# A change to a kernel

A Trainium2 kernel in raw Bass. Each change is traced through the code before it is run; then its result is given, and at the end why.

## The inputs

From the reference program:

~~~python
D_MODEL = 2048
BATCH = 1
SEQ = 256
DEPTH = 1
CTX_LEN = 256
GRID_W = 64
MIX_W = 2 * D_MODEL
SSD_W = MIX_W // 2
SSD_HEADS = 32
SSD_HEAD_DIM = SSD_W // SSD_HEADS
SSD_GROUPS = 8
SSD_STATE = 128
SSD_CHUNK = 128
CONV_W = 5
MLP_W = MIX_W - SSD_W
MLP_GROUPS = 16
MLP_GROUP_DIM = MLP_W // MLP_GROUPS
MLP_CHUNK = 128
GN = SSD_GROUPS * SSD_STATE
XBC_W = SSD_W + 2 * GN
DT_W = 2 * SSD_HEADS
IN_W = XBC_W + DT_W + SSD_W + 3 * MLP_W
EPS = 1e-6
DEPTH_2 = 2
N_EVEN = (DEPTH_2 + 1) // 2
N_ODD = DEPTH_2 // 2
A_HEAD_DIM = 64
A_HEADS = D_MODEL // 128
A_KV_HEADS = A_HEADS // 8
A_WIDTH = A_HEADS * A_HEAD_DIM
A_KV_WIDTH = A_KV_HEADS * A_HEAD_DIM
WINDOW = 128
A_BLOCK = 128
ROPE_THETA = 10000.0
B_HEAD_DIM = 128
B_HEADS = (D_MODEL // 2) // B_HEAD_DIM
B_WIDTH = B_HEADS * B_HEAD_DIM
B_CHUNK = 16
LB_FLOOR = 1e-30
C_HEAD_DIM = 128
C_HEADS = D_MODEL // C_HEAD_DIM
C_WIDTH = C_HEADS * C_HEAD_DIM
C_BLOCK = 128
EVEN_IN = sum(EVEN_SPLITS)
EVEN_MIX = A_WIDTH + B_WIDTH
def setup_inputs(seed=0):
    out = dict(first_inputs(seed))
    for name, value in second_inputs(seed + 1).items():
        if name != "x":
            out[name + "_2"] = value
    return out
def setup_inputs(seed=0):
    import zlib
    import numpy as np
    out = dict(_drawn_inputs(seed))
    spreads = {}
    factors = {'ctx': 4.622,
     'c_ctx': 4.426,
     'b_ada': 4.169,
     'g_post': 3.173,
     'conv_b': 8.0,
     'd_skip': 5.058,
     'g_ssd': 4.526,
     'g_v': 8.0,
     'b_s': 5.33,
     'g_mlp': 4.696,
     'ln_even_2': 4.652,
     'q_norm_a_2': 8.0,
     'k_norm_a_2': 8.0,
     'sinks_a_2': 7.825,
     'g_norm_b_2': 7.903,
     'ln_odd_2': 5.619}
    for name, (base, spread) in spreads.items():
        noise = np.random.default_rng([zlib.crc32(name.encode()), seed]).standard_normal(out[name].shape)
        drawn = base * np.exp(spread * noise) if base else spread * noise
        out[name] = __import__('jax').numpy.asarray(drawn.astype(out[name].dtype))
    for name, factor in factors.items():
        out[name] = (out[name] * factor).astype(out[name].dtype)
    return out
~~~

## The kernel

This version passes the check below. Parts that the changes do not touch are left out, as marked.

~~~python
import numpy as np
import concourse.bass as bass
from concourse import mybir
from contextlib import ExitStack
F32 = mybir.dt.float32
F32R = mybir.dt.float32r
ALU = mybir.AluOpType
ACT = mybir.ActivationFunctionType
AX = mybir.AxisListType
P = 128
D = 2048
KT = D // P
SEQ = 256
NT = SEQ // P
EPS = 1e-6
NCOL = 512
UPC = 8
GPC = 4
GRID_W, ROWS = 64, 4
SSD_W, HEADS, HD, GROUPS, STATE = 2048, 32, 64, 8, 128
# ... lines 21 to 97 left out
for _m in range(16):
    _at = len([x for x in PREFIX[:PREFIX.index(("w", 0, _m))] if x[0] in ("ada", "w")])
    LOADS.insert(_at - (4 if _m < 14 else 0), ("w", 0, _m))
VEC_AT = 14
def ada_slot(n):
# ... lines 103 to 108 stand in the diff
def pair_of(ph, j):
    return (j + PAIR0.get(ph, 0)) % 2
def banks_of(ph, mode, j):
    if mode == "wide":
        return [0, 1, 2, 3]
    if mode == "half":
        return [0, 1]
    if mode == "pair":
# ... lines 117 to 139 left out
def two_blocks_kernel(nc, ins, out):
    chunk0, c = {}, 0
    before, told = {}, {}
    uses, tells = [0] * 4, [0] * 4
    for name, n, mode, _ in PHASES:
        chunk0[name] = c
# ... lines 146 to 172 left out
    HHI = at("h_hi", 48, [P, 2, KT, SEQ], F32R)
    HLO = at("h_lo", 80, [P, 2, KT, SEQ], F32R)
# ... lines 175 to 181 left out
    STAT = at("stat", kb, [P, 64]); kb += 0.25
# ... lines 183 to 200 left out
    XH = at("x_h", 128, [P, NT, SSD_W])
# ... lines 202 to 206 left out
    XC = at("x_ctx", 185, [P, NT, 512])
# ... lines 208 to 211 left out
    V = at("v", 64, [P, NT, D])
# ... lines 213 to 216 left out
    Y = at("y", 64, [P, NT, D])
# ... lines 218 to 227 left out
    X1 = at("x1", 144, [P, NT, D])
    O = at("o", 64, [P, NT, D])
    XR = at("x_again", 96, [P, NT, D])
# ... lines 231 to 276 left out
    SB = [nc.alloc_psum_tensor(f"side{b}", [P, 512], F32) for b in range(4)]
    ctx = ExitStack()
    with ctx:
        def sem(name):
            return ctx.enter_context(nc.semaphore(name))
        con_in, vec_in, x_in, bc_in = sem("con_in"), sem("vec_in"), sem("x_in"), sem("bc_in")
# ... lines 283 to 286 left out
        hi_ready, lo_ready, unit_used = sem("hi_ready"), sem("lo_ready"), sem("unit_used")
# ... lines 288 to 294 left out
        z_ok, conv_ok, silu_ok, t_done, t_free = sem("z_ok"), sem("conv_ok"), sem("silu_ok"), sem("t_done"), sem("t_free")
# ... lines 296 to 302 left out
        t_ok, gate_ok, gate_free, tsq_ok, tstd_ok, tn_ok, h_turned, h_hi, h_lo = (sem(n) for n in (
            "t_ok", "gate_ok", "gate_free", "tsq_ok", "tstd_ok", "tn_ok", "h_turned", "h_hi", "h_lo"))
        yg_ok, ysq_ok, ystd_ok, yn_ok = (sem(n) for n in (
            "yg_ok", "ysq_ok", "ystd_ok", "yn_ok"))
        gg_done, gg_ok, osq_ok, o_ok, ostd_ok, x_ok = (sem(n) for n in (
# ... lines 308 to 320 left out
        y2_lo, aw_ok = sem("y2_lo"), sem("aw_ok")
        qk_ok, cv_ok, n3_ok, z_done, ab_ok, spm_ok, sum_done, w3_ok, oc_done, oc_ok = (sem(n) for n in (
            "qk_ok", "cv_ok", "n3_ok", "z_done", "ab_ok", "spm_ok", "sum_done", "w3_ok", "oc_done", "oc_ok"))
        stored = sem("stored")
        rows_in = [sem(f"rows_in{x}") for x in range(2)]
        def full(eng, ph, j, b, i=0, step=1):
            if b == banks_of(ph, mode_of[ph], j)[-1]:
                last = 2 * UPC - 1 if ph == "B0" else (chunk0[ph] + j + 1) * UPC
                eng.wait_ge(unit_used, last if isinstance(i, int) and i == 0 else i * (step * UPC) + last)
            else:
                eng.wait_ge(acc_done[b], told[ph, j][b] + 1 + i)
        block = ctx.enter_context(nc.Block())
        class Seq:
            def __init__(self, eng, s):
                self.eng, self.s, self.n, self.loop = eng, s, 0, None
            def __call__(self, ins):
# ... lines 337 to 339 left out
                self.eng.wait_ge(self.s, at_)
# ... lines 341 to 354 left out
        def vec_load(eng, tiles, t0, names, signal):
            for t, rows in enumerate(tiles, t0):
                for n, k in rows:
# ... lines 358 to 361 left out
                        src = src[0:128] if n == "conv_w0" else src[128:160]
                    else:
                        a = dram[n]
                        while len(a.shape) > 1 and a.shape[0] == 1:
                            a = a[0]
# ... lines 367 to 376 stand in the diff
                if not last:
                    one(c + 1, u, nn)
                if UPC + u in mid:
                    mid[UPC + u]()
            evict()
        @block.sync
        def _(sp):
            sp.dma_start(CON[:, 0:P], dram["const_a"][:, 0:P]).then_inc(con_in, 16)
            sp.dma_start(XIN[:, 0], dram["x"][0].rearrange("(t p) d -> p t d", p=P)).then_inc(x_in, 16)
            sp.dma_start(XIN[:, 1], dram["ctx"][0].rearrange("(t p) d -> p t d", p=P)).then_inc(ctx_in, 16)
            for kind, e, u in LOADS:
                if kind == "ada":
                    n = AW4 * e + u
                    if n == 9:
                        sp.wait_ge(turned, KT)
                    elif 6 <= n < 9:
                        sp.wait_ge(ada_used, n - 2)
                    elif n >= 12:
                        sp.wait_ge(ada_used, n - 5)
# ... lines 396 to 399 left out
                else:
                    k = u // 2 * 2
                    if u >= 4:
                        sp.wait_ge(lo_ready, u - 3)
                    if u % 2:
                        for o, col, n in ((0, SSD_W + NCOL, 256), (256, XBC_W, 64)):
                            sp.dma_start(RAW[:, u % 4, :, o:o + n], w_of["w_in"][:, k:k + 2, col:col + n]).then_inc(raw_in[u % 4], 16)
                    else:
                        sp.dma_start(RAW[:, u % 4], w_of["w_in"][:, k:k + 2, SSD_W:SSD_W + NCOL]).then_inc(raw_in[u % 4], 16)
            def load(ph, c, j, src, col, n, kt0=0, side=None):
                if not isinstance(c, int):
                    col = sp.snap(col)
                for u in range(UPC):
                    sp.wait_ge(lo_ready, c * UPC + u - 3)
# ... lines 414 to 432 left out
            sp.wait_ge(bg_ok, 4)
            sp.dma_start(WS[:], dram["w_s"][0].rearrange("g q k -> q g k")).then_inc(ws_in, 16)
            sp.wait_ge(st_done, 8)
            sp.dma_start(GV[:], dram["g_v"][0].partition_broadcast(P)).then_inc(gv_in, 16)
# ... lines 437 to 441 left out
            cO = chunk0["O1"]
            load("O1", cO, 0, "w_out", 0, NCOL, kt0=KT)
            def gate_load(b):
                for n in range(32):
                    if GATE_BEAT[n] == b:
                        if n >= 3:
                            sp.wait_ge(gate_used, n - 2)
# ... lines 449 to 451 left out
            sp.wait_ge(h_turned, 8)
            for j in range(1, 8):
                if j == 2:
                    sp.dma_start(XR[:], dram["x"][0].rearrange("(t p) d -> p t d", p=P)).then_inc(x_in, 16)
# ... lines 456 to 458 left out
            for name, at_, n in (("q_norm_a_2", 0, 64), ("k_norm_a_2", 64, 64), ("sinks_a_2", 128, 16)):
                sp.dma_start(NB[:, at_:at_ + n], dram[name][0].partition_broadcast(P)).then_inc(nb_in, 16)
            sp.dma_start(GNC[:], dram["g_norm_b_2"].rearrange("o p -> p o")).then_inc(nb_in, 16)
            sp.wait_ge(x_ok, 8)
            sp.dma_start(HM[:], dram["const_b"].rearrange("p (l q) -> p l q", l=8)).then_inc(hm_in, 16)
# ... lines 464 to 470 left out
            for j in range(4):
                load("O2", j + chunk0["O2"], 0, "w_out_even_2", j * NCOL, NCOL, kt0=8)
            C3 = chunk0["CQ0"]
            for q in range(4):
                for x in range(3):
# ... lines 476 to 491 stand in the diff
                done = []
                if mode in ("wide", "half", "pair"):
                    bank = SB[1:3] if mode == "pair" else ACC
                    for b in range(4 if mode == "wide" else 2):
                        for kk in range(2):
                            kt = 2 * u + kk
                            w = (WHI[:, s, kk, b * P:(b + 1) * P], WLO[:, s, kk, b * P:(b + 1) * P])
                            h = (HHI[:, :, kt, :], HLO[:, :, kt, :])
# ... lines 500 to 503 left out
                    if mode == "pair":
# ... lines 505 to 510 left out
                        done = [(0, o)]
                elif mode == "feat":
                    for b4 in range(4):
                        b = 2 * pair + b4 // 2
                        for kk in range(2):
                            kt = 2 * u + kk
                            w = (WHI[:, s, kk, b4 * P:(b4 + 1) * P], WLO[:, s, kk, b4 * P:(b4 + 1) * P])
                            h = (HHI[:, 0, kt, :], HLO[:, 0, kt, :])
                            for m, (l, r) in enumerate(passes(w, h)):
                                o = nc.tensor.matmul(ACC[b][:, (b4 % 2) * SEQ:(b4 % 2 + 1) * SEQ], l, r,
                                                     start=first and kk == 0 and m == 0 and b4 % 2 == 0,
                                                     stop=last and kk == 1 and m == 2, skip_group_check=True)
# ... lines 523 to 529 stand in the diff
                            h = tuple(H[:, kt, t * P:(t + 1) * P] for H in left(kt0))
                            w = (WHI[:, s, kk, 0:n], WLO[:, s, kk, 0:n])
                            for m, (l, r) in enumerate(passes(h, w)):
                                o = nc.tensor.matmul(ACC[b][:, 0:n], l, r, start=first and kk == 0 and m == 0,
# ... lines 534 to 548 stand in the diff
                            if n or not isinstance(i, int):
                                pe.wait_ge(acc_free[b], i + n)
                    lastu = last and u == UPC - 1
                    if u in ahead:
                        ahead[u]()
                    done = unit(ph, c, u, pair, first and u == 0, lastu, kt0, mode, turn)
# ... lines 555 to 560 stand in the diff
                pe.wait_ge(vec_in, 16 * 12)
                pe.wait_ge(vec_ok, 1)
                for t, r in enumerate(VEC_ROWS):
                    o = nc.tensor.transpose(SB[0][:, t * P:t * P + r], VR[0:r, t, :], con("ident", r)[:, 0:r])
                o.then_inc(vec_turned, 1)
            pe.wait_ge(sc_ok, 3)
# ... lines 567 to 580 left out
            def turn(kt):
# ... lines 582 to 589 left out
            for pos, (kind, r, u) in enumerate(PREFIX):
# ... lines 591 to 596 left out
                else:
                    if u == 0:
                        pe.wait_ge(xt_act, KT // 2)
                        pe.wait_ge(xt_dve, KT // 2)
# ... lines 601 to 603 left out
                    done = unit("BD" if u % 2 else "B0", 0, u // 2, 0, u < 2, u >= 14, m=u)
                    done[-1][1].then_inc(unit_used, 1)
                if pos == VEC_AT:
                    turn_vec()
            def turn_ctx_b(k, cb):
                n = 4 * k + cb
                pe.wait_ge(silu_ok, n + 1)
                if n >= 4:
                    pe.wait_ge(t_free, n - 3)
# ... lines 613 to 618 left out
                o.then_inc(t_done, 1)
            def turn_x(n, cb):
                pe.wait_ge(silu_ok, n + 1)
                pe.wait_ge(t_free, n - 3)
# ... lines 623 to 625 left out
                o.then_inc(t_done, 1)
# ... lines 627 to 729 left out
            cV, cU, cM, cS, cO = (chunk0[n] for n in ("V", "U", "M", "S", "O1"))
# ... lines 731 to 743 left out
            def gate_sum(q):
                pe.wait_ge(gate_used, q * 8 + 8)
                if q == 0:
                    pe.wait_ge(h_lo, 32)
                for k in range(4):
                    o = nc.tensor.matmul(SB[q][:, k:k + 1], GAC[:, k * P:(k + 1) * P], con("one")[:, 0:1],
                                         start=True, stop=True)
# ... lines 751 to 757 left out
            def turn_half(src, ok, n_ok, x, k0, prior):
                b = x % 4
                pe.wait_ge(ok, n_ok)
                if x >= 4:
                    pe.wait_ge(h_lo, 16 * k0 + 2 * (x - 3))
                else:
                    pe.wait_ge(prior[0], prior[1])
                for k in range(2):
                    for t in range(NT):
                        kt = 2 * x + k
                        o = nc.tensor.transpose(SB[b][:, k * SEQ + t * P:k * SEQ + (t + 1) * P], src[:, t, kt * P:(kt + 1) * P], con("ident"))
                o.then_inc(h_turned, 1)
            def gate_beats(j):
                def beat(b):
                    for q in range(4):
                        if b == GSUM_BEAT[q]:
                            gate_sum(q)
                        if b == GSUM_BEAT[q] + 3:
                            gate_rows(q)
                return {u: (lambda u=u: beat(8 * j + u)) for u in range(UPC)}
            chunk("S", cS + 2, 2, hooks={7: lambda: turn_half(T, tn_ok, 2, 0, 0, (y_ok, 8))})
            hk = {u: (lambda u=u: turn_half(T, tn_ok, 2, u + 1, 0, (y_ok, 8))) for u in range(7)}
# ... lines 780 to 797 stand in the diff
                        turn_head(L, x)
                    pe.wait_ge(h_lo, 16 * (L + 2) + 2 * u + 2)
                chunk(ph, c, 0, ahead={u: (lambda u=u: ahead(u)) for u in range(UPC)})
            def rstd_rows(L):
                pe.wait_ge(rstd_ok, L + 1)
                pe.wait_ge(h_lo, 16 * (L + 3))
# ... lines 804 to 807 left out
            def att_level(hb, l):
                n = hb * 9 + l
                if l == 0:
                    pe.wait_ge(ki_ok, hb + 1)
                    pe.wait_ge(bq_ok, hb + 1)
                    pe.wait_ge(h_lo, 48)
# ... lines 814 to 917 left out
            C2 = chunk0["BF0"]
# ... lines 919 to 925 left out
            chunk("O2", C2 + cc, 0, kt0=1, turn=8, hooks=beats2(cc),
                  ahead={u: (lambda u=u: pe.wait_ge(y2_lo, 2 * u + 2)) for u in range(UPC)})
            for j in range(1, 4):
                chunk("O2", C2 + cc + j, j, kt0=1, turn=8,
                      hooks={u + 1: (lambda u=u: turn_head(1, u)) for u in range(6)} if j == 3 else {})
            def stick_scores(h):
                pe.wait_ge(qk_ok, 4 * (h // 4) + 4)
                pe.wait_ge(h_lo, 64)
# ... lines 934 to 979 left out
            C3 = chunk0["CQ0"]
            beats3 = lambda cc: {u: (lambda u=u: side3(8 * cc + u)) for u in range(UPC)}
            head_chunk(1, "CQ0", C3, {3: (6, 7)})
            chunk("CK0", C3 + 1, 0, hooks={1: lambda: rstd_rows(1)})
            chunk("CV0", C3 + 2, 0)
            for j in range(9):
                chunk("CR", C3 + 3 + j, j, mode="tok" if j % 3 == 2 else "feat", hooks=beats3(3 + j))
            for j in range(4):
                chunk("CG", C3 + 12 + j, j, hooks=beats3(12 + j))
# ... lines 989 to 995 stand in the diff
            def hi(c, u, n):
                act.wait_ge(raw_in[u % 4], (c * 2 + (u // 4 + 1)) * 16 + (u % 2) * 64)
                if not (isinstance(c, int) and c * UPC + u < 4):
                    act.wait_ge(unit_used, c * UPC + (u - 3))
                act.copy(WHI[:, u % 4, :, 0:n], RAW[:, u % 4, :, 0:n]).then_inc(hi_ready, 1)
# ... lines 1001 to 1004 left out
            act.copy(SC[:, :, 0:2], VT[:, 0, 0:32].rearrange("p (s k) -> p k s", s=2)).then_inc(sc_ok, 1)
            def vec_out():
# ... lines 1007 to 1011 left out
                act.copy(VT[:, 3, 0:rest[3]], SB[0][:, 3 * P:3 * P + rest[3]]).then_inc(vec_ok, 1)
                act.copy(IDR[:], con("ident"))
            def xt_out(kt):
                act.wait_ge(turned, kt + 1)
                act.copy(XT[:, :, kt, :], ACC[kt % 4][:].rearrange("p (a t) -> p a t", a=2)).then_inc(xt_act, 1)
            def squares_in(t):
                act.wait_ge(ctx_in if t >= 2 else x_in, 16)
                if t:
                    act.wait_ge(nsq_ok, t)
                act.activation(JUNK[:], XIN[:, t // 2, t % 2, :], ACT.Square, accum_out=STAT[:, t:t + 1]).then_inc(nsq_ok, 1)
            def root_in():
                act.wait_ge(nrt_ok, 1)
                act.activation(STAT[:, 8:12], STAT[:, 4:8], ACT.Sqrt).then_inc(nrt_ok, 1)
            def norm_last():
                act.wait_ge(rec_ok, 1)
                act.activation(XIN[:, 1, 1, :], XIN[:, 1, 1, :], ACT.Copy, scale=STAT[:, 15:16]).then_inc(xn_ok, 1)
# ... lines 1028 to 1037 left out
            def z_out(z, bank):
                act.copy(grid(z)[:, :, 2:2 + GRID_W], rows(bank))
                act.copy(z[:, ZX + 2:ZX + 2 + SEQ], bank[:, SEQ:]).then_inc(z_ok, 1)
            def evict_pair():
                act.wait_ge(unit_used, 2 * UPC)
                for b in range(2):
                    z_out(ZB2[:, b, :], SB[1 + b])
                act.copy(DTC[:], SB[0][0:64, :]).then_inc(dtc_ok, 1)
            def evict_wide(n, c, i=0, ph="B0", j=0):
                for b in banks_of(ph, mode_of[ph], j):
# ... lines 1048 to 1050 left out
                    if not (isinstance(n, int) and n < 12):
                        act.wait_ge(t_done, n + b - 3)
# ... lines 1053 to 1055 left out
            def evict_feat(n, ph, j):
                for b4 in range(4):
# ... lines 1058 to 1060 left out
                    if n == 24:
                        act.wait_ge(t_done, n + b4 - 3)
                    act.copy(grid(ZB[:, b4])[:, :, 2:2 + GRID_W], rows(ACC[b][:, (b4 % 2) * SEQ:(b4 % 2 + 1) * SEQ])).then_inc(z_ok, 1)
# ... lines 1064 to 1071 left out
            def silu_x(n, cb):
                act.wait_ge(conv_ok, n + 1)
                act.activation(rows(ZB[:, cb, ZX + 2:ZX + 2 + SEQ]), grid(CV[:, cb])[:, :, 0:GRID_W], ACT.Silu)
                act.activation(CV[:, cb, ZX:], CV[:, cb, ZX:], ACT.Silu).then_inc(silu_ok, 1)
# ... lines 1076 to 1087 left out
            def cum_out():
                act.wait_ge(cums_done, 1)
                s = SB[2][:, 0:128].rearrange("p (t h) -> p t h", t=NT)
                act.copy(ACS[:, 0], s).then_inc(cums_ok, 1)
# ... lines 1092 to 1098 left out
                act.dma_start(acs_dram.rearrange("d h q -> (d h) q"), ART[:]).then_inc(stored, 16)
            def states_out(k):
                act.wait_ge(st_done, k * 2 + 1)
                for d in range(2):
                    act.wait_ge(st_done, k * 2 + d + 1)
                    act.copy(ST[:, d, bass.ds(k * 512, 512)], SB[d][:]).then_inc(st_free, 1)
            H = lambda f, *a: (lambda: f(*a))
            def first_hi(m):
                act.wait_ge(raw_in[m % 4], (m // 4 + 1) * (32 if m % 2 else 16))
                if m >= 4:
                    act.wait_ge(unit_used, m - 3)
                n = 320 if m % 2 else NCOL
                act.copy(WHI[:, m % 4, :, 0:n], RAW[:, m % 4, :, 0:n]).then_inc(hi_ready, 1)
# ... lines 1112 to 1132 left out
            X0, C0 = chunk0["X"], chunk0["C"]
            mid = {4 + cb: H(silu_b, 1, cb) for cb in range(4)}
            mid[3] = lambda: (dt_exp(), silu_b(0, 3))
            split_steps(act, hi, "X", X0, 0, mid, H(evict_wide, 8, X0, 0, "X", 0))
            split_steps(act, hi, "X", X0 + 1, 1, {3: cum_out, **{4 + cb: H(silu_x, 8 + cb, cb) for cb in range(4)}},
                        H(evict_wide, 12, X0 + 1, 0, "X", 1))
            with act.Fori(0, 2) as i:
# ... lines 1140 to 1146 stand in the diff
            mid[3] = H(states_out, 3)
            split_steps(act, hi, "C", C0 + 1, 1, mid, H(evict_feat, 28, "C", 1))
            def acc_wait(ph, j, b, i=0):
                full(act, ph, j, b, i, 2)
            def v_out(j):
                for t in range(NT):
# ... lines 1153 to 1155 left out
                    act.activation(ACC[b][:], ACC[b][:], ACT.Square,
                                   accum_out=STAT[:, 16 + 4 * t + j:17 + 4 * t + j]).then_inc(v_ok, 1)
                    act.wait_ge(v_ok, 2 * j + t + 1)
                    act.sem_inc(acc_free[b], 1)
            def v_std():
                act.wait_ge(vstd_ok, 1)
                act.activation(STAT[:, 26:28], STAT[:, 24:26], ACT.Sqrt).then_inc(vstd_ok, 1)
# ... lines 1163 to 1169 left out
            def cb_out(g):
                act.wait_ge(cb_done, g + 1)
                act.copy(CBS[:], SB[2][:].rearrange("p (k q) -> p k q", k=NT)).then_inc(cbs_ok, 1)
            def rows_load(g, x):
                if isinstance(g, int) and g == 0:
                    act.wait_ge(stored, 16)
# ... lines 1176 to 1207 left out
            cV, cU, cM, cS, cO = (chunk0[n] for n in ("V", "U", "M", "S", "O1"))
# ... lines 1209 to 1223 left out
            def squares(src, ok, n_ok, col, done_, n_prev=0):
                act.wait_ge(ok, n_ok)
                for t in range(NT):
                    for q in range(4):
                        if n_prev + 4 * t + q:
                            act.wait_ge(done_, n_prev + 4 * t + q)
                        act.activation(DUMP[:], src[:, t, q * NCOL:(q + 1) * NCOL], ACT.Square,
                                       accum_out=STAT[:, col + 4 * t + q:col + 4 * t + q + 1]).then_inc(done_, 1)
            def root(s, c):
                act.wait_ge(s, 1)
                act.activation(STAT[:, c + 2:c + 4], STAT[:, c:c + 2], ACT.Sqrt).then_inc(s, 1)
            def sqrt_table():
                act.activation(STAT[:, 62:63], STAT[:, 42:43], ACT.Sqrt)
            def gate_row_out(b):
                act.wait_ge(gg_done, b + 1)
                act.copy(GG[:, b * NCOL:(b + 1) * NCOL], SB[b][:]).then_inc(gg_ok, 1)
            def half_hi(dst, gname, x, k0):
                act.wait_ge(h_turned, 8 * k0 + x + 1)
                for k in range(2):
                    kt = 2 * x + k
                    act.activation(dst[:, kt, :], SB[x % 4][:, k * SEQ:(k + 1) * SEQ], ACT.Copy,
                                   scale=vec(gname, kt)).then_inc(h_hi, 1)
            def y_squares(j):
                act.wait_ge(yg_ok, 2 * j + 2)
                for t in range(NT):
                    if j or t:
                        act.wait_ge(ysq_ok, 2 * j + t)
                    act.activation(DUMP[:], Y[:, t, j * NCOL:(j + 1) * NCOL], ACT.Square,
                                   accum_out=STAT[:, 44 + 4 * t + j:45 + 4 * t + j]).then_inc(ysq_ok, 1)
# ... lines 1253 to 1257 left out
            mid[9] = H(half_hi, GHI, "g_mlp", 6, 0)
            mid[10] = lambda: (half_hi(GHI, "g_mlp", 7, 0), y_squares(1), y_squares(2))
            split_steps(act, hi, "S", cS + 3, 3, mid, H(gate_out, "S", 3, 0, 14))
            sqrt_table()
            hi(cO, 3, NCOL)
            y_squares(3)
            hi(cO, 4, NCOL)
# ... lines 1265 to 1279 stand in the diff
                    if r or t:
                        act.wait_ge(osq_ok, 2 * r + t)
                    act.activation(DUMP[:], ACC[b][:], ACT.Square,
                                   accum_out=STAT[:, 16 + 4 * t + r:17 + 4 * t + r]).then_inc(osq_ok, 1)
            def gate_beats(j):
                return {s: H(gate_row_out, q) for q in range(4)
                        for s in range(3, 11) if 8 * j + s == GSUM_BEAT[q] + 8}
            for r in range(4):
                if r:
# ... lines 1289 to 1307 stand in the diff
                first_half(x)
            hi(C2, 4, NCOL)
            first_half(4)
            first_half(5)
            hi(C2, 5, NCOL)
            first_half(6)
            first_half(7)
# ... lines 1315 to 1340 left out
            def att_wide(hb):
                n = hb * 9 + 8
                act.wait_ge(at_done, n + 1)
                act.copy(AT8[:, hb], SB[2 * (n % 2)][:].rearrange("p (h q) -> p h q", h=4)).then_inc(aw_ok, 1)
# ... lines 1345 to 1363 left out
            def head_roots():
                act.wait_ge(arms_ok, 1)
                act.activation(ST2[:, 1], ST2[:, 0], ACT.Sqrt).then_inc(arms_ok, 1)
            def qt_out(n):
                act.wait_ge(aq_turned, n + 1)
                dst = KTT[:] if n == 0 else QT[:, 2 * n - 2:2 * n, :]
                act.copy(dst, SB[n % 4][0:64, :].rearrange("p (h t) -> p h t", h=2)).then_inc(qt_ok, 1)
# ... lines 1371 to 1454 left out
            C3 = chunk0["CQ0"]
# ... lines 1456 to 1520 left out
            for j in range(4):
                split_steps(act, hi, "O3", C3 + 16 + j, j, {u: (lambda u=u: side3(8 * (16 + j) + u)) for u in range(3, 11)},
                            nothing, last=j == 3)
        @block.vector
        def _(dve):
            seq = Seq(dve, dve_seq)
            def lo(c, u, n):
                dve.wait_ge(hi_ready, c * UPC + (u + 1))
                dve.tensor_tensor(WLO[:, u % 4, :, 0:n], RAW[:, u % 4, :, 0:n],
                                  WHI[:, u % 4, :, 0:n].bitcast(F32), ALU.subtract).then_inc(lo_ready, 1)
# ... lines 1531 to 1574 left out
            def gate_col_out(q):
                dve.wait_ge(gsum_done, q + 1)
                s_ = slice(4 * q, 4 * q + 4)
                seq(dve.tensor_tensor(MOD[:, 5, s_], SB[q][:, 0:4], vec("b_ada", 32 + 4 * q, 4), ALU.add))
                dve.tensor_tensor(MOD[:, 4, s_], MOD[:, 5, s_], vec("g_post", 4 * q, 4), ALU.mult).then_inc(mod_ok, 1)
            def gate_mult(q):
                dve.wait_ge(gg_ok, q + 1)
                s_ = slice(q * NCOL, (q + 1) * NCOL)
                for t in range(NT):
                    seq(dve.tensor_tensor(O[:, t, s_], O[:, t, s_], GG[:, s_], ALU.mult))
            def gate_beats(j, more={}):
                def beat(s):
                    if s in more:
                        more[s]()
                    for n in range(32):
                        if GATE_BEAT[n] == 8 * j + s:
                            gate_mac(n)
                    for q in range(4):
                        if GSUM_BEAT[q] + 4 == 8 * j + s:
                            gate_col_out(q)
                        if q < 3 and GSUM_BEAT[q] + 9 == 8 * j + s:
                            gate_mult(q)
                return {s: (lambda s=s: beat(s)) for s in range(3, 11)}
# ... lines 1598 to 1650 left out
            def conv(n, blk, cb, ctx=True):
# ... lines 1652 to 1654 left out
                else:
                    dve.wait_ge(t_done, n - 3) if not (isinstance(n, int) and n >= 24) else None
# ... lines 1657 to 1662 left out
                dve.scalar_tensor_tensor(v[:, 0:end], z[:, 4:4 + end], w(4), v[:, 0:end], ALU.mult, ALU.add).then_inc(conv_ok, 1)
            def b_out(n, cb):
                dve.wait_ge(t_done, n + 1)
                dve.tensor_copy(BK[:, :, n * P:(n + 1) * P], SB[cb][:, 0:256].rearrange("p (t n) -> p t n", t=NT)).then_inc(t_free, 1)
            def x_out(k, cb):
                n = k * 4 + (8 + cb)
                dve.wait_ge(t_done, n + 1)
                s = SB[cb][:].rearrange("p (t n) -> p t n", t=4)
                dve.tensor_copy(XH[:, :, bass.ds(k * 512 + cb * P, P)], s[:, 0:2])
                dve.tensor_copy(XC[:, :, cb * P:(cb + 1) * P], s[:, 2:4]).then_inc(t_free, 1)
            def weigh(k, first=False):
                dve.wait_ge(t_free, k * 4 + 12)
# ... lines 1675 to 1683 left out
            def dt_bias():
                dve.wait_ge(dt_turned, 1)
                dve.wait_ge(bc_in, 64)
                dve.tensor_tensor(AW[:, 0], SB[3][:, 0:256].rearrange("p (t h) -> p t h", t=4),
                                  BCS[:, 0:64].unsqueeze(1).to_broadcast([P, 4, 64]), ALU.add).then_inc(dtr_ok, 1)
# ... lines 1689 to 1712 left out
            split_steps(dve, lo, "X", X0, 0, mid, lambda: None)
            def conv_mid(n, k):
                mid = {3 + cb: H(conv, n + cb, k * 4 + cb, cb) for cb in range(4)}
                for cb in range(4):
                    f = H(x_out, k, cb)
                    mid[5 + cb] = both(mid[5 + cb], f) if 5 + cb in mid else f
                return mid
            mid = conv_mid(8, 0)
            mid[4] = both(cum_in, mid[4])
            mid[9] = H(weigh, 0, True)
            split_steps(dve, lo, "X", X0 + 1, 1, mid, lambda: None)
            with dve.Fori(0, 2) as i:
                seq.enter(i, 16)
                mid = conv_mid(i * 4 + 12, i + 1)
# ... lines 1727 to 1733 stand in the diff
            split_steps(dve, lo, "C", C0 + 1, 1, {3 + cb: H(conv, 24 + cb, 24 + cb, cb, False) for cb in range(4)}, nothing)
            def ws_out(x):
                dve.wait_ge(ws_turned, x + 1)
                dve.wait_ge(silu_ok, 32)
                dve.tensor_copy(WST[:, 4 * x:4 * x + 4, :], SB[x][:].rearrange("p (g q) -> p g q", g=4)).then_inc(ws_ok, 1)
            def mean_root(ready, n, col, c, s):
                dve.wait_ge(ready, n)
                seq(dve.tensor_reduce(STAT[:, c:c + 2], STAT[:, col:col + 8].rearrange("p (t q) -> p t q", t=NT), AX.X, ALU.add))
                dve.tensor_scalar(STAT[:, c:c + 2], STAT[:, c:c + 2], 1.0 / D, EPS, ALU.mult, ALU.add).then_inc(s, 1)
            def invert(s, c):
                dve.wait_ge(s, 2)
                seq(dve.reciprocal(STAT[:, c + 2:c + 4], STAT[:, c + 2:c + 4]))
# ... lines 1746 to 1784 left out
            def y_sum(g):
                dve.wait_ge(y_done, g * 4 + 4)
                y = Y[:, :, bass.ds(g * 256, 256)]
                dve.tensor_tensor(y, SB[2][:].rearrange("p (t e) -> p t e", t=NT), y, ALU.add).then_inc(y_ok, 1)
# ... lines 1789 to 1801 left out
            cV, cU, cM, cS, cO = (chunk0[n] for n in ("V", "U", "M", "S", "O1"))
# ... lines 1803 to 1820 left out
            def t_norm():
                mean_root(tsq_ok, 8, 32, 40, tstd_ok)
                invert(tstd_ok, 40)
                for t in range(NT):
                    dve.tensor_scalar(T[:, t], T[:, t], STAT[:, 42 + t:43 + t], None, ALU.mult).then_inc(tn_ok, 1)
            def half_lo(dst, hi_t, gname, x, k0):
                for k in range(2):
                    kt = 2 * x + k
                    dve.wait_ge(h_hi, 16 * k0 + 2 * x + 2)
                    dve.scalar_tensor_tensor(dst[:, kt, :], SB[x % 4][:, k * SEQ:(k + 1) * SEQ], vec(gname, kt),
                                             hi_t[:, kt, :].bitcast(F32), ALU.mult, ALU.subtract).then_inc(h_lo, 1)
            split_steps(dve, lo, "S", cS + 2, 2, {5: t_norm}, H(gated, Y, "S", 2, 12, yg_ok))
            mid = {u: H(half_lo, GLO, GHI, "g_mlp", u - 3, 0) for u in range(3, 11)}
            split_steps(dve, lo, "S", cS + 3, 3, mid, H(gated, Y, "S", 3, 14, yg_ok))
            lo(cO, 3, NCOL)
            lo(cO, 4, NCOL)
            mean_root(ysq_ok, 8, 44, 52, ystd_ok)
            lo(cO, 5, NCOL)
            invert(ystd_ok, 52)
# ... lines 1840 to 1849 stand in the diff
            def lower_bound():
                dve.wait_ge(lb_sem, 2)
                seq(dve.reciprocal(LBC[:, 0], LBC[:, 5]))
                seq(dve.tensor_tensor(LBC[:, 1], LBC[:, 0], LBC[:, 5], ALU.mult))
                seq(dve.tensor_tensor(LBC[:, 0], LBC[:, 1], LBC[:, 1], ALU.subtract))
                seq(dve.tensor_scalar(LBC[:, 1], LBC[:, 0], -1.0, 1.0, ALU.mult, ALU.add))
# ... lines 1856 to 1863 stand in the diff
                    s = slice(r * NCOL, (r + 1) * NCOL)
                    if r < 3:
                        dve.tensor_copy(O[:, t, s], ACC[b][:]).then_inc(o_ok, 1)
                    else:
                        dve.wait_ge(gg_ok, 4)
                        dve.tensor_tensor(O[:, t, s], ACC[b][:], GG[:, s], ALU.mult).then_inc(o_ok, 1)
                    dve.wait_ge(o_ok, 2 * r + t + 1)
                    dve.sem_inc(acc_free[b], 1)
            for r in range(4):
# ... lines 1873 to 1887 stand in the diff
                dve.tensor_scalar(ST3[:, 8:10], ST3[:, 14:16], 1.0 / D, EPS, ALU.mult, ALU.add).then_inc(nrt_ok, 1)
                dve.wait_ge(nrt_ok, 2 * L + 4)
                dve.reciprocal(ST3[:, 12:14], ST3[:, 10:12]).then_inc(rstd_ok, 1)
            def rstd_rows(L):
                dve.wait_ge(rb_done, L + 1)
                seq(dve.tensor_copy(RB[:], SB[3][:, 0:SEQ]))
# ... lines 1894 to 1909 stand in the diff
            first_half(6)
            first_half(7)
            lo(C2, 6, NCOL)
            lo(C2, 7, NCOL)
            def feat_scale(ph, dst, n):
# ... lines 1915 to 1971 left out
            def head_means():
                dve.wait_ge(asq_ok, 2)
                seq(dve.tensor_reduce(ST2[:, 1], SQ[:].rearrange("p t (h e) -> p t h e", e=A_D), AX.X, ALU.add))
                dve.tensor_scalar(ST2[:, 0], ST2[:, 1], 1.0 / A_D, EPS, ALU.mult, ALU.add).then_inc(arms_ok, 1)
# ... lines 1976 to 2124 left out
            C3 = chunk0["CQ0"]
# ... lines 2126 to 2167 left out
                dve.tensor_tensor(flat(GLO), SB[2 + SIDE3_USER["turn", x] % 2][:], flat(GHI).bitcast(F32),
                                  ALU.subtract).then_inc(y2_lo, 1)
# ... lines 2170 to 2203 left out
        def _(pool):
# ... lines 2205 to 2248 left out
            pool.tensor_scalar(NEG3[:, 1], con("one"), -1.0, None, ALU.mult)
# ... lines 2250 to 2267 left out
~~~

## The check

Each version is built for the chip and then run in the instruction-level simulator with its race detector on. The run must end, and the outputs must be finite and agree with the reference within bounds. A version can fail by a data race, a semaphore race, a deadlock, NaN or inf, wrong values, a read of memory that it has not written, or a refusal by the build. The simulator fills memory that was never written with NaN and refuses most reads of bytes that still belong to an earlier tile.

## Change 1, to the kernel above

~~~diff
--- before.py
+++ after.py
@@ -103,6 +103,8 @@
     return n if n < 6 else 3 + n % 3 if n % 6 < 3 else n % 3
 def ada_uses(n):
     return len([m for m in range(n + 1) if ada_slot(m) == ada_slot(n)])
+X1_ORDER = [(0, 0), (0, 1), (1, 0), (1, 1), (0, 2), (1, 2), (0, 3), (1, 3)]
+X1_DONE = [1 + max(n for n, (_, p) in enumerate(X1_ORDER) if p == q) for q in range(4)]
 GATE_BEAT = [11 + 3 * n // 2 for n in range(32)]
 GSUM_BEAT = [GATE_BEAT[8 * q + 7] for q in range(4)]
 PAIR0 = {"BQ0": 1, "BQ1": 1, "AQ": 1, "BI": 1, "BG": 1, "AG": 1, "O2": 1, "CQ0": 1, "CV0": 1, "CG": 1, "O3": 1}
@@ -367,10 +369,11 @@
                         src = a if len(a.shape) == 2 else a.rearrange("(r p) -> r p", p=P)
                     r0 = VEC[n][1]
                     eng.dma_start(VR[r0:r0 + k, t, :], src).then_inc(signal, 16)
-        def split_steps(eng, one, ph, c, j, mid, evict, last=False, before_evict=3):
+        def split_steps(eng, one, ph, c, j, mid, evict, last=False, before_evict=3, start=3):
             n, nn = ncol_of[ph], next_ncol(ph, j)
             for u in range(3, UPC):
-                one(c, u, n)
+                if u >= start:
+                    one(c, u, n)
                 if u in mid:
                     mid[u]()
             for u in range(before_evict):
@@ -476,16 +479,19 @@
                     load("CR", C3 + 3 * q + x, 0, "w_in_odd_2", x * D + q * NCOL, NCOL)
             run("CG", "w_in_odd_2", 3 * D)
             run("O3", "w_out_odd_2", 0)
-            for j in range(4):
+            out_t = out[0].rearrange("(t p) d -> p t d", p=P)
+            for j in range(3):
                 sp.wait_ge(x_ok, 2 * j + 18)
-                sp.dma_start(out[0].rearrange("(t p) d -> p t d", p=P)[:, :, j * NCOL:(j + 1) * NCOL],
-                             X1[:, :, j * NCOL:(j + 1) * NCOL]).then_inc(stored, 16)
-            sp.wait_ge(stored, 80)
+                sp.dma_start(out_t[:, :, j * NCOL:(j + 1) * NCOL], X1[:, :, j * NCOL:(j + 1) * NCOL]).then_inc(stored, 16)
+            for t in range(NT):
+                sp.wait_ge(x_ok, 23 + t)
+                sp.dma_start(out_t[:, t, 3 * NCOL:], X1[:, t, 3 * NCOL:]).then_inc(stored, 16)
+            sp.wait_ge(stored, 96)
         @block.tensor
         def _(pe):
             def passes(l, r):
                 return ((l[0], r[0]), (l[0], r[1]), (l[1], r[0]))
-            def unit(ph, c, u, pair, first, last, kt0=0, mode=None, turn=0, m=None):
+            def unit(ph, c, u, pair, first, last, kt0=0, mode=None, turn=0, m=None, ts=range(NT)):
                 mode, n = mode_of[ph] if mode is None else mode, ncol_of.get(ph, NCOL)
                 pe.wait_ge(lo_ready, (c * UPC + u if m is None else m) + 1)
                 s = (u if m is None else m) % 4
@@ -523,7 +529,7 @@
                         if b4 % 2:
                             done.append((b, o))
                 else:
-                    for t in range(NT):
+                    for t in ts:
                         b = 2 * pair + t
                         for kk in range(2):
                             kt = (2 * u + kk + turn) % KT
@@ -534,15 +540,15 @@
                                                      stop=last and kk == 1 and m == 2)
                         done.append((b, o))
                 if last:
-                    for b, o in done[:-1]:
+                    for b, o in done if len(ts) == 1 and ts[0] == 0 else done[:-1]:
                         o.then_inc(acc_done[b], 1)
                 return done
             def left(kt0):
                 return {0: (HHI[:, 0], HLO[:, 0]), KT: (GHI, GLO), 1: (HHI[:, 1], HLO[:, 1])}[kt0]
-            def chunk(ph, c, j, i=0, hooks={}, kt0=0, first=True, last=True, pair=None, mode=None, turn=0, ahead={}):
+            def chunk(ph, c, j, i=0, hooks={}, kt0=0, first=True, last=True, pair=None, mode=None, turn=0, ahead={}, split=False):
                 mode = mode_of[ph] if mode is None else mode
                 pair = pair_of(ph, j) if pair is None else pair
-                for u in range(UPC):
+                for u in range(4 if split else UPC):
                     if u == 0 and first:
                         for b in banks_of(ph, mode_of[ph], j + 1 if mode == "tok2" else j):
                             n = before[ph, j][b]
@@ -555,6 +561,14 @@
                     done[-1][1].then_inc(unit_used, 1)
                     if u in hooks:
                         hooks[u]()
+                if split:
+                    for t in range(NT):
+                        for u in range(4, UPC):
+                            done = unit(ph, c, u, pair, False, u == UPC - 1, kt0, mode, turn, ts=(t,))
+                            if t:
+                                done[-1][1].then_inc(unit_used, 1)
+                            if t == 0 and u in hooks:
+                                hooks[u]()
             pe.wait_ge(con_in, 48)
             nc.tensor.transpose(SB[0][:, 0:32], VR[0:32, 0, :], con("ident", 32)[:, 0:32]).then_inc(vec_turned, 1)
             def turn_vec():
@@ -780,18 +794,20 @@
             chunk("S", cS + 3, 3, hooks=hk)
             pe.wait_ge(h_lo, 16)
             chunk("O1", cO, 0, kt0=KT, last=False, pair=0)
-            for x in range(8):
-                turn_half(Y, yn_ok, 2, x, 1, (h_lo, 16))
-            pe.wait_ge(h_lo, 32)
-            chunk("O1", cO + 1, 1, first=False, pair=0)
+            def y_ahead(u):
+                if u < 4:
+                    turn_half(Y, yn_ok, 2, 2 * u, 1, (h_lo, 16))
+                    turn_half(Y, yn_ok, 2, 2 * u + 1, 1, (h_lo, 16))
+                pe.wait_ge(h_lo, 16 + 2 * u + 2)
+            chunk("O1", cO + 1, 1, first=False, pair=0, ahead={u: (lambda u=u: y_ahead(u)) for u in range(UPC)})
             chunk("O1", cO + 2, 2, kt0=KT, last=False, pair=1, hooks=gate_beats(2))
             chunk("O1", cO + 3, 3, first=False, pair=1, hooks=gate_beats(3))
             chunk("O1", cO + 4, 4, kt0=KT, last=False, pair=0, hooks=gate_beats(4))
             chunk("O1", cO + 5, 5, first=False, pair=0, hooks=gate_beats(5))
             chunk("O1", cO + 6, 6, kt0=KT, last=False, pair=1, hooks=gate_beats(6))
-            chunk("O1", cO + 7, 7, first=False, pair=1, hooks=gate_beats(7))
+            chunk("O1", cO + 7, 7, first=False, pair=1, hooks=gate_beats(7), split=True)
             def turn_head(L, x):
-                turn_half(X1, x_ok, 8 * L + 2 * (x // 2) + 2, x, L + 2, ((gg_ok, 4), (y2_lo, 16))[L])
+                turn_half(X1, x_ok, 8 + 2 * (x // 2) + 2 if L else X1_DONE[x // 2], x, L + 2, ((gg_ok, 4), (y2_lo, 16))[L])
             def head_chunk(L, ph, c, turns):
                 def ahead(u):
                     for x in turns.get(u, ()):
@@ -989,7 +1005,7 @@
             chunk("O3", C3 + 16, 0, kt0=KT, hooks=beats3(16),
                   ahead={u: (lambda u=u: pe.wait_ge(y2_lo, 16 + u + 1)) for u in range(UPC)})
             for j in range(1, 4):
-                chunk("O3", C3 + 16 + j, j, kt0=KT)
+                chunk("O3", C3 + 16 + j, j, kt0=KT, split=j == 3)
         @block.scalar
         def _(act):
             seq = Seq(act, act_seq)
@@ -1140,7 +1156,13 @@
                 mid = {4 + cb: H(silu_x, i * 4 + 12 + cb, cb) for cb in range(4)}
                 mid[3] = H(states_out, i)
                 split_steps(act, hi, "X", i + (X0 + 2), 0, mid, H(evict_wide, i * 4 + 16, 0, i, "X", 2))
-            mid = {4 + cb: H(silu_x, 20 + cb, cb) for cb in range(4)}
+            def x_last(cb):
+                act.wait_ge(t_done, 20 + cb + 1)
+                s = SB[cb][:].rearrange("p (t n) -> p t n", t=4)
+                act.copy(XH[:, :, 1536 + cb * P:1536 + (cb + 1) * P], s[:, 0:2])
+                act.copy(XC[:, :, cb * P:(cb + 1) * P], s[:, 2:4]).then_inc(t_free, 1)
+            mid = {4: H(silu_x, 20, 0), 5: lambda: (silu_x(21, 1), x_last(0)), 6: lambda: (silu_x(22, 2), x_last(1)),
+                   7: lambda: (silu_x(23, 3), x_last(2)), 8: lambda: x_last(3)}
             mid[3] = H(states_out, 2)
             split_steps(act, hi, "C", C0, 0, mid, H(evict_feat, 24, "C", 0))
             mid = {4 + cb: H(silu_c, 0, cb) for cb in range(4)}
@@ -1265,15 +1287,18 @@
             root(ystd_ok, 52)
             for u in range(5, 8):
                 hi(cO, u, NCOL)
-            for x in range(8):
-                half_hi(HHI[:, 0], "g_ssd", x, 1)
             for u in range(3):
                 hi(cO + 1, u, NCOL)
+            for x in range(0, 8, 2):
+                half_hi(HHI[:, 0], "g_ssd", x, 1)
+                half_hi(HHI[:, 0], "g_ssd", x + 1, 1)
+                if x < 6:
+                    hi(cO + 1, 3 + x // 2, NCOL)
             def lower_bound_exp():
                 act.wait_ge(lb_sem, 1)
                 act.activation(LBC[:, 5], LBC[:, 5], ACT.Exp).then_inc(lb_sem, 1)
-            def o_out(r):
-                for t in range(NT):
+            def o_out(r, ts=range(NT)):
+                for t in ts:
                     b = 2 * (r % 2) + t
                     j = 2 * r + 1
                     acc_wait("O1", j, b)
@@ -1289,19 +1314,28 @@
                     mid = {4: lower_bound_exp} if r == 1 else gate_beats(2 * r)
                     split_steps(act, hi, "O1", cO + 2 * r, 2 * r, mid, nothing)
                 split_steps(act, hi, "O1", cO + 2 * r + 1, 2 * r + 1, gate_beats(2 * r + 1),
-                            H(o_out, r) if r < 3 else lambda: (sqrt_table(), o_out(3)))
-            root(ostd_ok, 56)
+                            H(o_out, r) if r < 3 else lambda: (sqrt_table(), o_out(3, (0,))),
+                            before_evict=3 if r < 3 else 0, start=6 if r == 0 else 3)
+            def o_root(t):
+                act.wait_ge(ostd_ok, 2 * t + 1)
+                act.activation(STAT[:, 58 + t:59 + t], STAT[:, 56 + t:57 + t], ACT.Sqrt).then_inc(ostd_ok, 1)
+            C2 = chunk0["BF0"]
+            hi(C2, 0, NCOL)
+            o_root(0)
+            hi(C2, 1, NCOL)
+            hi(C2, 2, NCOL)
+            o_out(3, (1,))
+            o_root(1)
             def in_squares(L, q):
                 for t in range(NT):
+                    act.wait_ge(x_ok, 8 + 2 * q + t + 1 if L else X1_DONE[q])
                     n = 8 * L + 2 * q + t
-                    act.wait_ge(x_ok, n + 1)
                     act.wait_ge(nsq_ok, n + 4)
                     act.activation(D3[:], X1[:, t, q * NCOL:(q + 1) * NCOL], ACT.Square,
                                    accum_out=ST3[:, 4 * t + q:4 * t + q + 1]).then_inc(nsq_ok, 1)
             def in_root(L):
                 act.wait_ge(nrt_ok, 2 * L + 3)
                 act.activation(ST3[:, 10:12], ST3[:, 8:10], ACT.Sqrt).then_inc(nrt_ok, 1)
-            C2 = chunk0["BF0"]
             first_half = lambda x: half_hi(HHI[:, 0], "ln_even_2", x, 2)
             hi(C2, 3, NCOL)
             for x in range(4):
@@ -1727,7 +1761,7 @@
                 mid[9] = H(weigh, i + 1)
                 split_steps(dve, lo, "X", i + (X0 + 2), 0, mid, lambda: None)
                 seq.leave(2)
-            mid = conv_mid(20, 3)
+            mid = {3 + cb: H(conv, 20 + cb, 12 + cb, cb) for cb in range(4)}
             mid[9] = H(weigh, 3)
             split_steps(dve, lo, "C", C0, 0, mid, lambda: None)
             nothing = lambda: None
@@ -1840,10 +1874,13 @@
             for t in range(NT):
                 dve.tensor_scalar(Y[:, t], Y[:, t], STAT[:, 54 + t:55 + t], None, ALU.mult).then_inc(yn_ok, 1)
                 lo(cO, 6 + t, NCOL)
-            for x in range(8):
-                half_lo(HLO[:, 0], HHI[:, 0], "g_ssd", x, 1)
             for u in range(3):
                 lo(cO + 1, u, NCOL)
+            for x in range(0, 8, 2):
+                half_lo(HLO[:, 0], HHI[:, 0], "g_ssd", x, 1)
+                half_lo(HLO[:, 0], HHI[:, 0], "g_ssd", x + 1, 1)
+                if x < 6:
+                    lo(cO + 1, 3 + x // 2, NCOL)
             def lower_bound_start():
                 lb = vec("lower_bounds_2", 0, 8)
                 dve.tensor_tensor(LBC[:, 5], lb, lb, ALU.subtract).then_inc(lb_sem, 1)
@@ -1856,8 +1893,8 @@
                 seq(dve.tensor_scalar(LBC[:, 5], LBC[:, 0], LB_FLOOR, None, ALU.max))
                 dve.tensor_tensor(LBC[:, 2], LBC[:, 5], LBC[:, 0], ALU.subtract).then_inc(lb_sem, 1)
                 dve.wait_ge(lb_sem, 3)
-            def o_part(r):
-                for t in range(NT):
+            def o_part(r, ts=range(NT)):
+                for t in ts:
                     b = 2 * (r % 2) + t
                     full(dve, "O1", 2 * r + 1, b)
                     dve.wait_ge(osq_ok, 2 * r + t + 1)
@@ -1873,15 +1910,22 @@
                 if r:
                     more = {3: lower_bound_start, 5: lower_bound} if r == 1 else {}
                     split_steps(dve, lo, "O1", cO + 2 * r, 2 * r, gate_beats(2 * r, more), nothing)
-                split_steps(dve, lo, "O1", cO + 2 * r + 1, 2 * r + 1, gate_beats(2 * r + 1), H(o_part, r))
-            mean_root(osq_ok, 8, 16, 56, ostd_ok)
-            invert(ostd_ok, 56)
-            dve.wait_ge(x_in, 32)
-            def x_part(q):
+                split_steps(dve, lo, "O1", cO + 2 * r + 1, 2 * r + 1, gate_beats(2 * r + 1),
+                            H(o_part, r) if r < 3 else H(o_part, 3, (0,)), before_evict=3 if r < 3 else 0,
+                            start=6 if r == 0 else 3)
+            def o_mean(t):
+                dve.wait_ge(osq_ok, 7 + t)
+                seq(dve.tensor_reduce(STAT[:, 56 + t:57 + t], STAT[:, 16 + 4 * t:20 + 4 * t], AX.X, ALU.add))
+                dve.tensor_scalar(STAT[:, 56 + t:57 + t], STAT[:, 56 + t:57 + t], 1.0 / D, EPS, ALU.mult,
+                                  ALU.add).then_inc(ostd_ok, 1)
+            def o_invert(t):
+                dve.wait_ge(ostd_ok, 2 * t + 2)
+                seq(dve.reciprocal(STAT[:, 58 + t:59 + t], STAT[:, 58 + t:59 + t]))
+            def x_part(n):
+                t, q = X1_ORDER[n]
                 s_ = slice(q * NCOL, (q + 1) * NCOL)
-                for t in range(NT):
-                    dve.scalar_tensor_tensor(X1[:, t, s_], O[:, t, s_], STAT[:, 58 + t:59 + t], XR[:, t, s_],
-                                             ALU.mult, ALU.add).then_inc(x_ok, 1)
+                dve.scalar_tensor_tensor(X1[:, t, s_], O[:, t, s_], STAT[:, 58 + t:59 + t], XR[:, t, s_],
+                                         ALU.mult, ALU.add).then_inc(x_ok, 1)
             def rstd(L):
                 dve.wait_ge(nsq_ok, 8 * L + 12)
                 seq(dve.tensor_reduce(ST3[:, 14:16], ST3[:, 0:8].rearrange("p (t q) -> p t q", t=NT), AX.X, ALU.add))
@@ -1894,16 +1938,29 @@
             twice = RB[:].unsqueeze(1).to_broadcast([P, 2, SEQ])
             C2 = chunk0["BF0"]
             first_half = lambda x: half_lo(HLO[:, 0], HHI[:, 0], "ln_even_2", x, 2)
+            o_mean(0)
+            lo(C2, 0, NCOL)
+            o_invert(0)
+            dve.wait_ge(x_in, 32)
             x_part(0)
             x_part(1)
+            lo(C2, 1, NCOL)
+            o_mean(1)
+            o_part(3, (1,))
+            o_invert(1)
+            x_part(2)
+            x_part(3)
+            first_half(0)
+            lo(C2, 2, NCOL)
+            first_half(1)
+            x_part(4)
+            x_part(5)
             lo(C2, 3, NCOL)
-            first_half(0)
-            first_half(1)
-            x_part(2)
             first_half(2)
             first_half(3)
+            x_part(6)
+            x_part(7)
             lo(C2, 4, NCOL)
-            x_part(3)
             first_half(4)
             first_half(5)
             lo(C2, 5, NCOL)
~~~

### Trace

1. Hunks in order.
 - `X1_ORDER`, `X1_DONE`: an order and counts for the x_ok increments.
 - `split_steps`: gains `start`; `before_evict` already existed.
 - Final store: the last column block goes out as two DMAs, `stored` target 96.
 - `unit`: gains `ts`, and an acc_done increment for t=0.
 - `chunk`: gains `split`, running units 4..7 once per t.
 - O1 on PE: turns of Y are spread over chunk cO+1 by `y_ahead`. Chunk cO+7 is split.
 - `turn_head`: new x_ok counts. The last O3 chunk is split.
 - ACT: `x_last` takes the last XH/XC evacuation from SB[0..3], and increments t_free.
 - ACT and DVE: g_ssd halves are interleaved with hi/lo of cO+1. `o_out`/`o_part` go per t, and chunk 7 passes `before_evict=0`.
 - DVE: mean, inverse and `x_part` per t (osq_ok, ostd_ok, x_ok).

2. X1 counts. `X1_ORDER` puts q=0 at positions 0 and 2, q=1 at 1 and 3, q=2 at 4 and 5, q=3 at 6 and 7. `X1_DONE` is [3, 4, 6, 8]. DVE runs x_part(0..3) before first_half(0), so turn_head(0) waiting for 3 is served. The L=1 counts stay 8+2q+2. No disagreement.

3. Final store. Three DMAs plus two is 80, and the one `acs_dram` increment of 16 gives 96. The waits x_ok 23 and 24 are the last two increments, j=3 with t=0,1. The old total was 4·16+16=80, which agrees.

4. `x_last`. Does it write the same place as x_out(3, cb)? That used `bass.ds(k * 512 + cb * P, P)`, 1536+cb·128: the same. ACT may read PSUM and write SBUF. Can its t_free increment meet a PE wait meant for DVE's? DVE's conv(20) follows x_out for n=19 on its FIFO, and silu_x(20) waits conv_ok 21 before `x_last(0)` runs. So DVE's 20 increments come first. DVE's own reads of XC in weigh(2) precede conv(20) too.

5. Removing x_out(3, cb) also removes DVE's waits t_done 21..24, while conv(n≥24) has no t_done wait of its own. Does conv(24) overwrite CV under a transpose? `mid[9] = H(weigh, 3)` waits t_free 24, and each of the last four increments follows its t_done wait in `x_last`. That closes it.

6. `y_ahead`. At u=0, turns x=0,1 give h_turned 9,10, then h_lo ≥ 18. ACT has hi(cO+1,0..2) done, then half_hi 0,1; DVE follows with half_lo 0,1, making h_lo 20. Unit 0 runs. At u=1, turns 2,3; DVE has lo(3) after hi(3), whose wait is unit_used (cO+1)·8, all of cO. At u=3, x=7 waits h_lo 24, reached after half_lo 3. hi(cO+1,5) waits for units 0 and 1, which need h_lo 18 and 20: no cycle. The bank SB[x%4] is reused only after its half_lo. O aliases Y at 64, but o_part(0) waits for all of chunk 1.

7. `start=6` for r=0 skips units 3..5, already converted, and still runs mid[3..5]. DVE's gate_mac(0), beat 11, moves after lo(5). SP's gate_load for n=3 waits gate_used 1. Where SP calls it relative to raw loads is in lines left out, so that cycle cannot be decided here.

8. Split chunk cO+7. Units 0..3 increment unit_used by 4, and hi(c,7) waits c·8+4. Units 4..7 thus sit in slots 0..3 for both passes, and are released only at t=1. On the last unit of t=0 `o.then_inc(acc_done[b], 1)` marks bank 2. `done[:-1]` is empty for t=1, whose last matmul carries unit_used. `full` waits unit_used for the last bank: consistent. Hooks fire during t=0, so gate_rows at beat GSUM+3 is still called.

9. ACT's `split_steps` for chunk 7 has `before_evict=3 if r < 3 else 0`. The mids at 8, 9, 10 are called only inside `for u in range(before_evict)`, by `if UPC + u in mid: mid[UPC + u]()`. With 0 that loop has no trip. Does gate_beats(7) hold any key from 8 to 10?

10. The beats: GATE_BEAT[n] = 11 + 3n//2. For n=7, 15, 23, 31 this is 21, 33, 45, 57. ACT places `gate_row_out` where 8j+s = GSUM_BEAT[q]+8, that is 29, 41, 53, 65. With s in 3..10: 29 is j=3, s=5; 41 is j=4, s=9; 53 is j=6, s=5; 65 is j=7, s=9. j=6 would need s=17 for 65, so q=3 is placed only at j=7, s=9. `gate_row_out(3)` was reached through mid[9] and is now never issued.

11. Does DVE lose a beat likewise? Its last mac, beat 57, is j=6, s=9, with before_evict 3. gate_col_out(3) is 61, j=7, s=5. gate_mult(2) is 54, j=6, s=6. Nothing is lost. PE has gate_sum(3) at j=7, u=1 and gate_rows(3) at u=4, so gg_done can reach 4; only the ACT evacuation is missing.

12. Consequence: gg_ok is raised by `act.copy(GG[...], SB[b][:]).then_inc(gg_ok, 1)` for b=0,1,2 only, and stops at 3. DVE's `H(o_part, 3, (0,))` has r=3, so it takes `dve.wait_ge(gg_ok, 4)` and stops. ACT passes o_out(3,(0,)), whose waits are PE's bank and osq_ok. It issues hi(C2,0) and stands at o_root(0), `act.wait_ge(ostd_ok, 1)`. That increment is o_mean(0) on DVE, after the blocked o_part. PE's turn_head also wants x_ok, from DVE. ACT's printed order up to o_root(0) contains no other gate_row_out(3), so nothing later on that queue can rescue it.

13. Weighing. The lost mid[9] is certain on every schedule and stalls DVE, ACT and PE before any output is stored. The per-t chain afterwards (osq_ok 7, 8; ostd_ok 1..4) is never exercised. The SP gate load position is only undecided, and would be a hang as well. No race was found on the way. The forecast is a deadlock, with DVE waiting for gg_ok 4 at a value of 3.

Verdict before the run: it deadlocks (chance of passing: 3 in 100).

### Result

The version deadlocked.

~~~text
DeadlockException: Deadlock detected!
simulate(): machine quiescent with 10 timeline(s) still parked — deadlock:
  The program has branches, so an instruction said to be still to come may never run.
  Core 0: DVE is stuck at I-18457 (TensorTensor, kernel.py:1906): gg_ok (Sem197) is 3 and must be >= 4. Everything found on this core that adds to it has run; ACT I-14508 (TensorCopy, kernel.py:1261) is the last in program order.
  Core 0: SP is stuck at I-922 (DMACopy, kernel.py:418): lo_ready (Sem125) is 264 and must be >= 265. DVE I-18465 (TensorTensor, kernel.py:1563) would add 1, but comes 4 instructions after I-18457, where DVE is stuck; 295 more instructions would add to it.
  Core 0: ACT is stuck at I-14547 (Activation, kernel.py:1321): ostd_ok (Sem200) is 0 and must be >= 1. DVE I-18463 (TensorScalarPtr, kernel.py:1919) would add 1, but comes 3 instructions after I-18457, where DVE is stuck; 3 more instructions would add to it.
  Core 0: PL is stuck at I-20112 (TensorScalarPtr, kernel.py:2305): h_turned (Sem189) is 16 and must be >= 32. PE I-6462 (Matmult, kernel.py:782) would add 1, but comes 4 instructions after I-6458, where PE is stuck; 15 more instructions would add to it.
~~~

## Trying a fix

Steps 9 to 12 of the trace found it. The message fits: gg_ok is 3 against 4, and ACT I-14508 at kernel.py:1261 is the third and last `gate_row_out` copy. The repair must issue the fourth before ACT reaches `o_root(0)`; the chunk's evict callback does so.

~~~diff
--- before.py
+++ after.py
@@ -1315,5 +1315,5 @@
                     split_steps(act, hi, "O1", cO + 2 * r, 2 * r, mid, nothing)
                 split_steps(act, hi, "O1", cO + 2 * r + 1, 2 * r + 1, gate_beats(2 * r + 1),
-                            H(o_out, r) if r < 3 else lambda: (sqrt_table(), o_out(3, (0,))),
+                            H(o_out, r) if r < 3 else lambda: (gate_row_out(3), sqrt_table(), o_out(3, (0,))),
                             before_evict=3 if r < 3 else 0, start=6 if r == 0 else 3)
             def o_root(t):
~~~

The callback raises gg_ok to 4 exactly once, because mid[9] stays unreached. It waits for gg_done 4, which PE's hook at u=4 of the first pass supplies after ACT and DVE have converted the units it needs, so no cycle appears. The ostd_ok chain counts 1 to 4 in order. The remaining risk is a race or count in the later per-t code, first exercised now and partly in left-out lines; a pass is likelier. Chance of passing: 80 in 100.

The patched version passed the check.

The run confirms that the fourth `gate_row_out` closes the deadlock and that the per-t chain behind it completes; the patched version was not run on a chip. The patch cures the fault: the copy into `GG` and its increment are both issued. It gives up no hunk of the change, `before_evict=0` included. ACT's O3 calls keep the default of three trips, so their keys 8 to 10 need no mending. The body of `gate_rows` is in left-out lines, so that PE's hook at u=4 raises gg_done to 4 without a cycle is shown by the run and not by the printed code. No hunk was tested alone.

## Why change 1 failed

A callback under a key from 8 to 10 runs only if `before_evict` gives `split_steps` enough trips. The rule that decides the case is that a wait for a count needs increments that add up to at least that count to be issued. In the printed code only `gate_row_out` raises `gg_ok`, and the message reports that everything found that adds to it had run.

In the kernel before the change, the default of three trips called the key 9 callback. The Trainium skill's page "Debugging Trainium Hangs" lists unsatisfiable semaphore waits as a cause of hangs, so a chip would hang too (not run).

The trace in hindsight. The forecast of the deadlock was right. Steps 9 and 10 decided it, and step 12 followed it to the stops of DVE and ACT that the run reported. Step 7 left open whether SP's gate load, in left-out lines, could form a cycle with the later `gate_mac(0)`. The patched version keeps `start=6` and passes in the simulator, so no such cycle stops it there. The message also settles step 6: PE, ACT and DVE got past the interleaved Y halves. The split chunk and the per-t chain of steps 8 and 13 complete in the patched version.

To carry over. When a loop that also dispatches callbacks by key is given fewer trips, list every key the callers still register for that call, on each engine, and check that each semaphore they increment still reaches its waited value.
